# A change to a kernel

A Trainium2 kernel in Tile. Each change is traced through the code before it is run; then its result is given, and at the end why.

## The inputs

From the reference program:

~~~python
D_MODEL = 1024
BATCH = 1
SEQ = 1024
DEPTH = 1
CHUNK = 64
D_MIX = D_MODEL
EPS = 1e-6
GM_WIDTH = D_MIX // 4
GM_HEADS = 4
GM_HEAD_DIM = GM_WIDTH // GM_HEADS
GM_BLOCK = 128
CV_WIDTH = D_MIX // 4
CV_KERNEL = 31
DN_WIDTH = D_MIX // 2
DN_HEAD_DIM = 128
DN_HEADS = DN_WIDTH // DN_HEAD_DIM
DN_CONV = 4
D_FF = -(-8 * D_MODEL // (3 * 256)) * 256
SPLIT_SIZES = (GM_WIDTH, GM_WIDTH, CV_WIDTH, CV_WIDTH,
               DN_WIDTH, DN_WIDTH, DN_WIDTH, DN_WIDTH, DN_HEADS, DN_HEADS)
D_PROJ = 2 * GM_WIDTH + 2 * CV_WIDTH + 4 * DN_WIDTH + 2 * DN_HEADS
kernel_name = "hybrid_gmlp_conv_deltanet_block"
_first_inputs = setup_inputs
_narrow_inputs = setup_inputs
~~~

The reference program's inputs, by name, type and shape:

~~~text
x: float32 [1, 1024, 1024]
mix_norm_g: float32 [1, 1024]
w_in: float32 [1, 1024, 3080]
gm_ln_g: float32 [1, 256]
gm_ln_b: float32 [1, 256]
gm_ws: float32 [1, 4, 128, 128]
gm_bs: float32 [1, 4, 128]
cv_dw_w: float32 [1, 31, 256]
cv_dw_b: float32 [1, 256]
cv_ln_g: float32 [1, 256]
cv_ln_b: float32 [1, 256]
dn_conv_w: float32 [1, 4, 1536]
dn_a_log: float32 [1, 4]
dn_dt_bias: float32 [1, 4]
dn_norm_g: float32 [1, 128]
w_out: float32 [1, 1024, 1024]
ffn_norm_g: float32 [1, 1024]
w_gate: float32 [1, 1024, 2816]
w_up: float32 [1, 1024, 2816]
w_down: float32 [1, 2816, 1024]
final_norm_g: float32 [1024]
~~~

## The kernel

This version passes the check below. Parts that the changes do not touch are left out, as marked.

~~~python
from contextlib import ExitStack
import concourse.bass as bass
import concourse.tile as tile
from concourse import mybir
from concourse.masks import make_identity, make_upper_triangular
from concourse._compat import with_exitstack
F32 = mybir.dt.float32
F32R = mybir.dt.float32r
BF16 = mybir.dt.bfloat16
AF = mybir.ActivationFunctionType
ALU = mybir.AluOpType
PSUM = bass.MemoryType.PSUM
DRAM = bass.MemoryType.DRAM
P = 128
T = 1024
D = 1024
H = 512
KT = 8
NC = 8
NH = 4
EPS = 1e-6
NEG = -1e30
FT = 22
GROUPS = [4, 4, 4, 4, 4, 2]
V_MIXG, V_FFNG, V_FING = 0, 8, 16
V_DWB, V_LNG, V_LNB, V_NG, V_BS = 24, 26, 28, 30, 31
V_CONV, V_DW = 35, 83
V_ALL = 145
@with_exitstack
def tile_kernel(ctx: ExitStack, tc: tile.TileContext, xT, xtok, wt, wub, wv, wout, wg, wu, wd, wdl,
                vecs, rows, wsT, out):
    nc = tc.nc
    PE, ACT, DVE, POOL = nc.tensor, nc.scalar, nc.vector, nc.gpsimd
    const = ctx.enter_context(tc.tile_pool(name="const", bufs=1))
# ... lines 35 to 41 stand in the diff
    paux = ctx.enter_context(tc.tile_pool(name="paux", bufs=4, space=PSUM))
    def dt(name, dtype=F32):
        return dp.tile([P, H], dtype, tag="d", name=name)
    def d3(name, dtype=F32):
        return dp.tile([P, NH, P], dtype, tag="d", name=name)
    def c4(name, shape):
        return c4p.tile(shape, F32, tag="c4", name=name)
    def mm_ps(name):
        return pmm.tile([P, H], F32, tag="mm", name=name)
    def aux3(name):
        return paux.tile([P, NH, P], F32, tag="aux", name=name)
    def aux(name):
        return paux.tile([P, H], F32, tag="aux", name=name)
    def f32(ap):
        return ap.bitcast(F32)
    def split(src, name):
        hi, lo = dt(f"{name}_h", F32R), dt(f"{name}_l", F32R)
        ACT.copy(hi, src)
        DVE.tensor_tensor(lo, src, f32(hi), op=ALU.subtract)
        return hi, lo
    vec = const.tile([P, V_ALL], F32, name="vec")
    nc.sync.dma_start(vec, vecs)
    ident = const.tile([P, P], F32, name="ident")
    make_identity(nc, ident)
    identb = const.tile([P, P], BF16, name="identb")
    DVE.tensor_copy(identb, ident)
    tri = const.tile([P, P], F32, name="tri")
    make_upper_triangular(nc, tri, val=1.0, diag=True)
    maskneg = const.tile([P, P], BF16, name="maskneg")
    mtmp = const.tile([P, P], F32, name="mtmp")
    POOL.memset(mtmp, 0.0)
    POOL.affine_select(out=mtmp, in_=mtmp, compare_op=ALU.is_ge, fill=NEG, base=0,
                       pattern=[[1, P]], channel_multiplier=-1)
    DVE.tensor_copy(maskneg, mtmp)
    ones = const.tile([P, P], F32, name="ones")
# ... lines 77 to 90 stand in the diff
            ACT.activation(hi, s, AF.Copy, scale=vec[:, V_MIXG + kt:V_MIXG + kt + 1])
# ... lines 92 to 136 stand in the diff
            for a, b in ((hi, xh), (hi, xl), (lo, xh)):
                for hf in range(2):
                    PE.matmul(ps[hf], lhsT=a[:, kt * P:(kt + 1) * P], rhs=b[kt][hf],
                              start=(kt == 0 and a is hi and b is xh), stop=(kt == KT - 1 and a is lo))
# ... lines 141 to 147 stand in the diff
        w = lambda m: vec[:, V_CONV + 4 * ct + m:V_CONV + 4 * ct + m + 1]
        DVE.tensor_scalar(acc, pre[:, 1:1 + T], w(0), None, op0=ALU.mult)
# ... lines 150 to 175 stand in the diff
    for c in range(NC):
        hf, i = divmod(c, NH)
        ps = mm_ps(f"pu{c}")
        for kt in range(KT):
            hi, lo = wparts[kt // 3]
            o = (kt % 3) * 264
            for a, b in ((xh, hi), (xl, hi), (xh, lo)):
                PE.matmul(ps[:, 0:264], lhsT=a[kt][hf][:, i * P:(i + 1) * P], rhs=b[:, o:o + 264],
# ... lines 184 to 238 stand in the diff
    DVE.scalar_tensor_tensor(az, z, -1.0, z, op0=ALU.mult, op1=ALU.max)
    e = const.tile([P, NC, NH], F32, name="e")
    ACT.activation(e, az, AF.Exp, scale=-1.0)
    s1 = const.tile([P, NC, NH], F32, name="s1")
    DVE.tensor_scalar(s1, e, 2.0, None, op0=ALU.add)
    DVE.reciprocal(s1, s1)
    DVE.tensor_tensor(s1, s1, e, op=ALU.mult)
    s2 = const.tile([P, NC, NH], F32, name="s2")
    DVE.tensor_tensor(s2, s1, s1, op=ALU.mult)
    pl = const.tile([P, NC, NH], F32, name="pl")
    DVE.tensor_scalar(pl, s2, 1.0 / 19, None, op0=ALU.mult)
    for m in (17, 15, 13, 11, 9, 7, 5, 3):
        DVE.scalar_tensor_tensor(pl, pl, 1.0 / m, s2, op0=ALU.add, op1=ALU.mult)
    DVE.scalar_tensor_tensor(pl, pl, 1.0, s1, op0=ALU.add, op1=ALU.mult)
    DVE.tensor_scalar(z, z, 0.0, None, op0=ALU.max)
    DVE.scalar_tensor_tensor(pl, pl, 2.0, z, op0=ALU.mult, op1=ALU.add)
    ea = const.tile([P, NH], F32, name="ea")
    ACT.activation(ea, rowb[:, 512:516], AF.Exp)
    la = const.tile([P, NC, NH], F32, name="la")
    DVE.scalar_tensor_tensor(la, pl, -1.0, ea[:, None, :].to_broadcast([P, NC, NH]), op0=ALU.mult, op1=ALU.mult)
    beta = const.tile([P, NC, NH], F32, name="beta")
# ... lines 260 to 272 stand in the diff
    ngam = const.tile([P, NC, NH], F32, name="ngam")
    DVE.tensor_scalar(ngam, gps[:, 0], -1.0, None, op0=ALU.mult)
    ekd = const.tile([P, NC, NH], F32, name="ekd")
    DVE.tensor_tensor(ekd, gps[:, 1], ngam, op=ALU.add)
    ACT.activation(ekd, ekd, AF.Exp)
    egl = const.tile([P, NC, NH], F32, name="egl")
    ACT.activation(egl, gps[:, 1], AF.Exp)
# ... lines 280 to 287 stand in the diff
        hf, i = divmod(c, NH)
        cs = slice(i * P, (i + 1) * P)
        pa = aux3(f"grow{c}")
        for h in range(NH):
            PE.matmul(pa[:, h], lhsT=la[:, c, h:h + 1].to_broadcast([P, P]), rhs=tri, start=(h == 0), stop=False,
                      skip_group_check=True)
        eg = d3(f"eg{c}")
        ACT.activation(eg, pa, AF.Exp)
        PE.matmul(pa, lhsT=identb, rhs=maskneg[:, None, :].to_broadcast([P, NH, P]), start=False, stop=True,
                  skip_group_check=True)
        DT = d3(f"DT{c}")
        for h in range(NH):
            ACT.activation(DT[:, h], pa[:, h], AF.Exp, bias=ngam[:, c, h:h + 1])
        pk = aux3(f"kk{c}")
        for h in range(NH):
            PE.matmul(pk[:, h], lhsT=kh[hf][:, h, cs], rhs=kh[hf][:, h, cs], start=True, stop=True)
        lt = d3(f"lt{c}")
        for h in range(NH):
            DVE.scalar_tensor_tensor(lt[:, h], pk[:, h], bk[:, c, h:h + 1], DT[:, h], op0=ALU.mult, op1=ALU.mult)
        nc.sync.dma_start(LTd[c], lt)
        for b in range(4):
            bs = slice(b * 32, (b + 1) * 32)
            p0 = c * 16 + b * 4
            nc.sync.dma_start(blk[p0:p0 + 4], LTd[c, bs, :, bs].rearrange("j h i -> h j i"))
        pq = aux3(f"qk{c}")
        for h in range(NH):
            PE.matmul(pq[:, h], lhsT=kh[hf][:, h, cs], rhs=qh[hf][:, h, cs], start=True, stop=True)
        DVE.tensor_tensor(DT, pq, DT, op=ALU.mult)
        nc.sync.dma_start(QKd[c], DT)
        POOL.tensor_tensor(qh[hf][:, :, cs], qh[hf][:, :, cs], eg, op=ALU.mult)
# ... lines 318 to 333 stand in the diff
        ACT.activation(acc, acc, AF.Silu)
        for hf in range(2):
            pt = aux3(f"vt{h}{hf}")
            for i in range(NH):
                c = hf * NH + i
# ... lines 339 to 401 stand in the diff
        if c < NC - 1:
            pS = aux3(f"S{c}")
            for h in range(NH):
                PE.matmul(pS[:, h], lhsT=kd[:, h], rhs=u[:, h], start=True, stop=True)
            S = d3(f"Sn{c}")
            if c == 0:
                DVE.tensor_copy(S, pS)
            else:
                for h in range(NH):
                    DVE.scalar_tensor_tensor(S[:, h], So[:, h], egl[:, c, h:h + 1], pS[:, h],
                                             op0=ALU.mult, op1=ALU.add)
        po = aux3(f"o{c}")
        for h in range(NH):
# ... lines 415 to 431 stand in the diff
        g = c4(f"cg{j}", [P, T])
        for hf in range(2):
            hs = slice(hf * H, (hf + 1) * H)
            DVE.tensor_tensor(g[:, hs], pg[hf], rbc[:, hs], op=ALU.mult)
        ACT.activation(g, g, AF.Sigmoid)
        POOL.tensor_tensor(g, g, rbc, op=ALU.mult)
        pa = proj(load_w(wt[j], f"wca{j}"), f"pca{j}")
        y = c4(f"cy{j}", [P, T + 30])
        POOL.memset(y[:, 0:30], 0.0)
# ... lines 441 to 452 stand in the diff
    for c in range(NC):
        hf, i = divmod(c, NH)
        ps = aux(f"cvt{c}")
        for j in range(2):
            PE.transpose(ps[:, j * P:(j + 1) * P], ycv[j][:, c * P:(c + 1) * P], ident)
        ACT.copy(ytk[hf][:, i], ps[:, 0:256])
        st = sp.tile([P, 6], F32, name="st")
        DVE.bn_stats(st, ytk[hf][:, i])
        DVE.bn_aggr(mvc[:, c], st)
    rstd_of(cr, mvc, "c")
    for c in range(NC):
# ... lines 464 to 471 stand in the diff
            y = dt(f"ybt{j}{hf}")
# ... lines 473 to 486 stand in the diff
        mix = []
        for kt in range(4):
            t = dt(f"yab{kt}{hf}")
# ... lines 490 to 501 stand in the diff
            if n % 4 == 0:
                x1[hf][n // 4] = kqp.tile([P, NH, H], F32, tag="kq", name=f"x1{hf}{n}")
            hi, lo = load_w(wout[n], f"wo{hf}{n}")
            xr = dt(f"xr{hf}{n}")
            nc.sync.dma_start(xr, xT[n, :, hf * H:(hf + 1) * H])
            ps = mm_ps(f"po{hf}{n}")
            for kt in range(KT):
                mh, ml = mix[kt]
                for a, b in ((hi, mh), (hi, ml), (lo, mh)):
                    PE.matmul(ps, lhsT=a[:, kt * P:(kt + 1) * P], rhs=b,
                              start=(kt == 0 and a is hi and b is mh), stop=(kt == KT - 1 and a is lo))
            dst = x1[hf][n // 4][:, n % 4]
            DVE.tensor_tensor(dst, ps, xr, op=ALU.add)
            if n == 0:
                ACT.activation(acc, dst, AF.Square)
            else:
                ACT.activation(xr, dst, AF.Square)
                POOL.tensor_tensor(acc, acc, xr, op=ALU.add)
        ps = aux(f"ssx{hf}")
        PE.matmul(ps, lhsT=ones, rhs=acc, start=True, stop=True)
        ACT.activation(acc, ps, AF.Sqrt, bias=epsc, scale=1.0 / D)
        DVE.reciprocal(acc, acc)
        for n in range(KT):
            t = dt(f"h2{hf}{n}")
            DVE.scalar_tensor_tensor(t, x1[hf][n // 4][:, n % 4], vec[:, V_FFNG + n:V_FFNG + n + 1], acc,
                                     op0=ALU.mult, op1=ALU.mult)
            h2[n][hf] = split(t, f"h2s{hf}{n}")
    def gate_up(f, hf, wgt, wut):
        pss = []
        for hi, lo in (wgt, wut):
            ps = mm_ps(f"ff{f}{hf}")
            for kt in range(KT):
                mh, ml = h2[kt][hf]
                for a, b in ((hi, mh), (hi, ml), (lo, mh)):
                    PE.matmul(ps, lhsT=a[:, kt * P:(kt + 1) * P], rhs=b,
                              start=(kt == 0 and a is hi and b is mh), stop=(kt == KT - 1 and a is lo))
            pss.append(ps)
        s = dt(f"fs{f}{hf}")
        ACT.activation(s, pss[0], AF.Silu)
        DVE.tensor_tensor(s, s, pss[1], op=ALU.mult)
        return split(s, f"ff{f}{hf}")
    f0 = 0
    for gi, gn in enumerate(GROUPS):
        last = gi == len(GROUPS) - 1
        ff = {}
        for fp in range(f0, f0 + gn):
            ws = (load_w(wg[fp], f"wg{fp}"), load_w(wu[fp], f"wu{fp}"))
            for hf in range(2):
                ff[fp, hf] = gate_up(fp, hf, *ws)
        if not last:
            for n2 in range(4):
                hi, lo = load_w(wd[gi, n2], f"wd{gi}{n2}")
                for n in (2 * n2, 2 * n2 + 1):
                    for hf in range(2):
                        ps = mm_ps(f"pd{gi}{n}{hf}")
                        for k in range(gn):
                            o = ((n % 2) * gn + k) * P
                            fh, fl = ff[f0 + k, hf]
                            for a, b in ((hi, fh), (hi, fl), (lo, fh)):
                                PE.matmul(ps, lhsT=a[:, o:o + P], rhs=b, start=(k == 0 and a is hi and b is fh),
                                          stop=(k == gn - 1 and a is lo))
                        dst = x1[hf][n // 4][:, n % 4]
                        DVE.tensor_tensor(dst, ps, dst, op=ALU.add)
        else:
            wl = [load_w(wdl[i], f"wdl{i}") for i in range(2)]
            for hf in range(2):
                acc = dt(f"sqf{hf}")
                for n in range(KT):
                    hi, lo = wl[n // 4]
                    ps = mm_ps(f"pd{gi}{n}{hf}")
                    for k in range(gn):
                        o = ((n % 4) * gn + k) * P
                        fh, fl = ff[f0 + k, hf]
                        for a, b in ((hi, fh), (hi, fl), (lo, fh)):
                            PE.matmul(ps, lhsT=a[:, o:o + P], rhs=b, start=(k == 0 and a is hi and b is fh),
                                      stop=(k == gn - 1 and a is lo))
                    dst = x1[hf][n // 4][:, n % 4]
                    DVE.tensor_tensor(dst, ps, dst, op=ALU.add)
                    if n == 0:
                        ACT.activation(acc, dst, AF.Square)
                    else:
                        t = dt(f"sqt{hf}{n}")
                        ACT.activation(t, dst, AF.Square)
                        POOL.tensor_tensor(acc, acc, t, op=ALU.add)
                ps = aux(f"ssf{hf}")
                PE.matmul(ps, lhsT=ones, rhs=acc, start=True, stop=True)
                ACT.activation(acc, ps, AF.Sqrt, bias=epsc, scale=1.0 / D)
                DVE.reciprocal(acc, acc)
                for n in range(KT):
                    t = dt(f"out{hf}{n}")
                    DVE.scalar_tensor_tensor(t, x1[hf][n // 4][:, n % 4], vec[:, V_FING + n:V_FING + n + 1], acc,
                                             op0=ALU.mult, op1=ALU.mult)
                    nc.sync.dma_start(out[n * P:(n + 1) * P, hf * H:(hf + 1) * H], t)
        f0 += gn
def _layout(np, i):
    def c(a):
        return np.ascontiguousarray(a)
    def tiles(w):
        k, n = w.shape
        return c(w.reshape(k // P, P, n // P, P).transpose(2, 1, 0, 3)).reshape(n // P, P, k)
    def col(a):
        return c(a.reshape(-1, P).T)
    x = i["x"][0]
    w = i["w_in"][0]
    ub = np.concatenate([w[:, 0:256], w[:, 3072:3080]], axis=1).reshape(KT, P, 264).transpose(1, 0, 2)
    wub = np.zeros((3, P, 1024), np.float32)
    for g, (a, b) in enumerate(((0, 3), (3, 6), (6, 8))):
        wub[g, :, 0:(b - a) * 264] = ub[:, a:b].reshape(P, -1)
    wv = c(w[:, 256:512].reshape(2, 4, P, 256).transpose(0, 2, 1, 3)).reshape(2, P, 1024)
    d = i["w_down"][0]
    d5 = d[0:20 * P].reshape(5, 4, P, 4, 2, P)
    wd = c(d5.transpose(0, 3, 2, 4, 1, 5)).reshape(5, 4, P, 1024)
    dl = d[20 * P:].reshape(2, P, 2, 4, P)
    wdl = c(dl.transpose(2, 1, 3, 0, 4)).reshape(2, P, 1024)
    conv = i["dn_conv_w"][0].reshape(4, 12, P).transpose(2, 1, 0).reshape(P, 48)
    dw = i["cv_dw_w"][0].reshape(31, 2, P).transpose(2, 1, 0).reshape(P, 62)
    vecs = np.concatenate([col(i["mix_norm_g"][0]), col(i["ffn_norm_g"][0]), col(i["final_norm_g"]),
                           col(i["cv_dw_b"][0]), col(i["cv_ln_g"][0]), col(i["cv_ln_b"][0]),
                           col(i["dn_norm_g"][0]), c(i["gm_bs"][0].T), conv, dw], axis=1)
    rows = np.concatenate([i["gm_ln_g"][0], i["gm_ln_b"][0], i["dn_a_log"][0], i["dn_dt_bias"][0]])[None]
    return {
        "xT": c(x.T).reshape(KT, P, T), "xtok": c(x).reshape(NC, P, D),
        "wt": tiles(w[:, 512:3072]), "wub": wub, "wv": wv, "wout": tiles(i["w_out"][0]),
        "wg": tiles(i["w_gate"][0]), "wu": tiles(i["w_up"][0]), "wd": wd, "wdl": wdl,
        "vecs": c(vecs), "rows": c(rows), "wsT": c(i["gm_ws"][0].transpose(2, 0, 1)),
    }
def kernel(**inputs):
# ... lines 629 to 635 left out
    for name, a in _layout(_np, {k: _np.asarray(v) for k, v in inputs.items()}).items():
        arrays[f"in_{name}_dram"] = a
        args.append(nc.dram_tensor(f"in_{name}_dram", a.shape, _mybir.dt.from_np(a.dtype), kind="ExternalInput").ap())
    args.append(nc.dram_tensor("out_0_dram", (D, T), F32, kind="ExternalOutput").ap())
# ... lines 640 to 642 left out
    return _np.ascontiguousarray(r.results[0]["out_0_dram"].T).reshape(1, T, D)
~~~

## The check

Each version is built for the chip and then run in the instruction-level simulator with its race detector on. The run must end, and the outputs must be finite and agree with the reference within bounds. A version can fail by a data race, a semaphore race, a deadlock, NaN or inf, wrong values, a read of memory that it has not written, or a refusal by the build. The simulator fills memory that was never written with NaN and refuses most reads of bytes that still belong to an earlier tile. Tile gives a tile its slot at its first write; tiles of one tag take their slots in the order in which the code first writes them, while other ready work may be reordered; a deadlock over slots is found when the kernel is built.

## Change 1, to the kernel above

~~~diff
--- before.py
+++ after.py
@@ -35,7 +35,7 @@
     wp = ctx.enter_context(tc.tile_pool(name="wp", bufs=3))
     kqp = ctx.enter_context(tc.tile_pool(name="kqp", bufs=4))
     c4p = ctx.enter_context(tc.tile_pool(name="c4p", bufs=6))
-    dp = ctx.enter_context(tc.tile_pool(name="dp", bufs=50))
+    dp = ctx.enter_context(tc.tile_pool(name="dp", bufs=48))
     sp = ctx.enter_context(tc.tile_pool(name="sp", bufs=2))
     dram = ctx.enter_context(tc.tile_pool(name="dram", bufs=1, space=DRAM))
     pmm = ctx.enter_context(tc.tile_pool(name="pmm", bufs=4, space=PSUM))
@@ -77,14 +77,34 @@
     DVE.memset(ones, 1.0)
     epsc = const.tile([P, 1], F32, name="epsc")
     DVE.memset(epsc, EPS)
-    maskA = const.tile([P, P], F32, name="maskA")
-    DVE.memset(maskA, 0.0)
-    DVE.memset(maskA[0:32, 32:64], 1.0)
-    DVE.memset(maskA[64:96, 96:128], 1.0)
     xh, xl = [[None, None] for _ in range(KT)], [[None, None] for _ in range(KT)]
+    def split_w(hi, lo, raw):
+        ACT.copy(hi, raw)
+        DVE.tensor_tensor(lo, raw, f32(hi), op=ALU.subtract)
+    def w_tiles(name):
+        return (wp.tile([P, 1024], F32R, tag="hi", name=f"{name}_h"),
+                wp.tile([P, 1024], F32R, tag="lo", name=f"{name}_l"))
+    def load_w(src, name, n=1024):
+        raw = wp.tile([P, 1024], F32, tag="raw", name=f"{name}_r", bufs=2)
+        hi, lo = w_tiles(name)
+        nc.sync.dma_start(raw[:, 0:n], src)
+        split_w(hi[:, 0:n], lo[:, 0:n], raw[:, 0:n])
+        return hi, lo
+    NS = 3
+    w0 = [w_tiles(f"wk{h}") for h in range(NS)]
+    w0r = [c4(f"wkr{h}", [P, 1024]) for h in range(NS)]
+    ps0 = [[(mm_ps if h < 2 else aux)(f"pk{h}{hf}") for hf in range(2)] for h in range(NS)]
     for kt in range(KT):
+        if kt % 2 == 0:
+            for h in range(NS):
+                ws = slice(kt * P, (kt + 2) * P)
+                nc.sync.dma_start(w0r[h][:, ws], wt[8 + h, :, ws])
         raw = c4(f"xraw{kt}", [P, T])
         nc.sync.dma_start(raw, xT[kt])
+        if kt % 2 == 0:
+            for h in range(NS):
+                ws = slice(kt * P, (kt + 2) * P)
+                split_w(w0[h][0][:, ws], w0[h][1][:, ws], w0r[h][:, ws])
         for hf in range(2):
             hi, lo = dt(f"xh{kt}{hf}", F32R), dt(f"xl{kt}{hf}", F32R)
             s = raw[:, hf * H:(hf + 1) * H]
@@ -92,45 +112,41 @@
             DVE.scalar_tensor_tensor(lo, s, vec[:, V_MIXG + kt:V_MIXG + kt + 1], f32(hi),
                                      op0=ALU.mult, op1=ALU.subtract)
             xh[kt][hf], xl[kt][hf] = hi, lo
-    def load_w(src, name, n=1024):
-        raw = wp.tile([P, 1024], F32, tag="raw", name=f"{name}_r", bufs=2)
-        hi = wp.tile([P, 1024], F32R, tag="hi", name=f"{name}_h")
-        lo = wp.tile([P, 1024], F32R, tag="lo", name=f"{name}_l")
-        nc.sync.dma_start(raw[:, 0:n], src)
-        ACT.copy(hi[:, 0:n], raw[:, 0:n])
-        DVE.tensor_tensor(lo[:, 0:n], raw[:, 0:n], f32(hi[:, 0:n]), op=ALU.subtract)
-        return hi, lo
+        for h in range(NS):
+            hi, lo = w0[h]
+            for a, b in ((hi, xh), (hi, xl), (lo, xh)):
+                for hf in range(2):
+                    PE.matmul(ps0[h][hf], lhsT=a[:, kt * P:(kt + 1) * P], rhs=b[kt][hf],
+                              start=(kt == 0 and a is hi and b is xh), stop=(kt == KT - 1 and a is lo))
     rowb = const.tile([P, 520], F32, name="rowb")
     wsm = const.tile([P, NH, P], F32, name="wsm")
     r = const.tile([P, NC], F32, name="r")
     rbc = const.tile([P, T], F32, name="rbc")
-    def token_scale():
-        row1 = const.tile([1, 520], F32, name="row1")
-        nc.sync.dma_start(row1, rows)
-        POOL.partition_broadcast(rowb, row1, channels=P)
-        nc.sync.dma_start(wsm, wsT)
-        for h in range(NH):
-            POOL.affine_select(out=wsm[:, h], in_=wsm[:, h], compare_op=ALU.is_ge, fill=0.0, base=0,
-                               pattern=[[1, P]], channel_multiplier=-1)
-        ss = const.tile([P, NC], F32, name="ss")
-        for c in range(NC):
-            xt = c4(f"xtok{c}", [P, T])
-            nc.sync.dma_start(xt, xtok[c])
-            if c % 2:
-                ACT.activation(xt, xt, AF.Square, accum_out=ss[:, c:c + 1])
-            else:
-                DVE.scalar_tensor_tensor(xt, xt, 1.0, xt, op0=ALU.mult, op1=ALU.mult,
-                                         accum_out=ss[:, c:c + 1])
-        rt = const.tile([P, NC], F32, name="rt")
-        ACT.activation(rt, ss, AF.Sqrt, bias=epsc, scale=1.0 / D)
-        DVE.reciprocal(r, rt)
-        for hf in range(2):
-            ps = aux3(f"rb{hf}")
-            for i in range(NH):
-                c = hf * NH + i
-                PE.matmul(ps[:, i], lhsT=r[:, c:c + 1].to_broadcast([P, P]), rhs=ident, start=True, stop=True)
-            DVE.tensor_copy(rbc[:, hf * H:(hf + 1) * H], ps.rearrange("p a b -> p (a b)"))
-    def proj(wtile, name, xs=None):
+    row1 = const.tile([1, 520], F32, name="row1")
+    ss = const.tile([P, NC], F32, name="ss")
+    for c in range(NC):
+        xt = c4(f"xtok{c}", [P, T])
+        nc.sync.dma_start(xt, xtok[c])
+        if c % 2:
+            ACT.activation(xt, xt, AF.Square, accum_out=ss[:, c:c + 1])
+        else:
+            DVE.scalar_tensor_tensor(xt, xt, 1.0, xt, op0=ALU.mult, op1=ALU.mult, accum_out=ss[:, c:c + 1])
+    rt = const.tile([P, NC], F32, name="rt")
+    ACT.activation(rt, ss, AF.Sqrt, bias=epsc, scale=1.0 / D)
+    DVE.reciprocal(r, rt)
+    for hf in range(2):
+        ps = aux3(f"rb{hf}")
+        for i in range(NH):
+            c = hf * NH + i
+            PE.matmul(ps[:, i], lhsT=r[:, c:c + 1].to_broadcast([P, P]), rhs=ident, start=True, stop=True)
+        DVE.tensor_copy(rbc[:, hf * H:(hf + 1) * H], ps.rearrange("p a b -> p (a b)"))
+    nc.sync.dma_start(row1, rows)
+    POOL.partition_broadcast(rowb, row1, channels=P)
+    nc.sync.dma_start(wsm, wsT)
+    for h in range(NH):
+        POOL.affine_select(out=wsm[:, h], in_=wsm[:, h], compare_op=ALU.is_ge, fill=0.0, base=0,
+                           pattern=[[1, P]], channel_multiplier=-1)
+    def proj(wtile, name):
         hi, lo = wtile
         ps = [mm_ps(f"{name}_{hf}") for hf in range(2)]
         for kt in range(KT):
@@ -141,7 +157,7 @@
         return ps
     def conv4(ps, ct, name):
         pre = c4(f"pre{name}", [P, T + 4])
-        DVE.memset(pre[:, 0:4], 0.0)
+        POOL.memset(pre[:, 0:4], 0.0)
         for hf in range(2):
             DVE.tensor_tensor(pre[:, 4 + hf * H:4 + (hf + 1) * H], ps[hf], rbc[:, hf * H:(hf + 1) * H], op=ALU.mult)
         acc = c4(f"acc{name}", [P, T])
@@ -150,26 +166,24 @@
         for m in range(1, 4):
             DVE.scalar_tensor_tensor(acc, pre[:, 1 + m:1 + m + T], w(m), acc, op0=ALU.mult, op1=ALU.add)
         return acc
+    kh = [kqp.tile([P, NH, H], F32, tag="kq", name=f"k{i}") for i in range(2)]
     qh = [kqp.tile([P, NH, H], F32, tag="kq", name=f"q{i}") for i in range(2)]
-    kh = [kqp.tile([P, NH, H], F32, tag="kq", name=f"k{i}") for i in range(2)]
     sums = const.tile([P, 2, NC, NH], F32, name="sums")
-    def qk_head(h, which):
+    def qk_head(ps, h, which):
         dst = (qh, kh)[which]
-        ps = proj(load_w(wt[4 + 4 * which + h], f"w{which}{h}"), f"p{which}{h}")
-        if which == 0 and h == 0:
-            token_scale()
         acc = conv4(ps, 4 * which + h, f"{which}{h}")
-        pss = paux.tile([P, NC], F32, tag="aux", name=f"pss{which}{h}")
         for hf in range(2):
             ACT.activation(dst[hf][:, h], acc[:, hf * H:(hf + 1) * H], AF.Silu)
-            sq = dt(f"sq{which}{h}{hf}")
-            ACT.activation(sq, dst[hf][:, h], AF.Square)
+            pt = aux3(f"sqt{which}{h}{hf}")
             for i in range(NH):
-                c = hf * NH + i
-                PE.matmul(pss[:, c:c + 1], lhsT=sq[:, i * P:(i + 1) * P], rhs=ones[:, 0:1], start=True, stop=True)
-        DVE.tensor_scalar(sums[:, which, :, h], pss, EPS, None, op0=ALU.add)
-    for h in range(NH):
-        qk_head(h, 0)
+                PE.transpose(pt[:, i], dst[hf][:, h, i * P:(i + 1) * P], ident)
+            for i in range(NH):
+                junk = sp.tile([P, P], BF16, name="junk")
+                ACT.activation(junk, pt[:, i], AF.Square, accum_out=sums[:, which, hf * NH + i, h:h + 1])
+    for h in range(NS):
+        qk_head(ps0[h], h, 1)
+    for h in range(NS, NH):
+        qk_head(proj(load_w(wt[8 + h], f"wk{h}"), f"pk{h}"), h, 1)
     ba = const.tile([P, NC, 8], F32, name="ba")
     ug = [c4(f"ug{i}", [P, NH, 256]) for i in range(2)]
     wparts = [load_w(wub[i, :, 0:n * 264], f"wub{i}", n * 264) for i, n in enumerate((3, 3, 2))]
@@ -184,55 +198,6 @@
                           start=(kt == 0 and a is xh and b is hi), stop=(kt == KT - 1 and b is lo))
         ACT.activation(ug[hf][:, i], ps[:, 0:256], AF.Gelu, scale=r[:, c:c + 1])
         DVE.tensor_scalar(ba[:, c], ps[:, 256:264], r[:, c:c + 1], None, op0=ALU.mult)
-    wparts = [load_w(wv[i], f"wv{i}") for i in range(2)]
-    vg = [c4(f"vg{i}", [P, NH, 256]) for i in range(2)]
-    mv = const.tile([P, NC, 2], F32, name="mv")
-    for c in range(NC):
-        hf, i = divmod(c, NH)
-        ps = mm_ps(f"pv{c}")
-        for kt in range(KT):
-            hi, lo = wparts[kt // 4]
-            o = (kt % 4) * 256
-            for a, b in ((xh, hi), (xl, hi), (xh, lo)):
-                PE.matmul(ps[:, 0:256], lhsT=a[kt][hf][:, i * P:(i + 1) * P], rhs=b[:, o:o + 256],
-                          start=(kt == 0 and a is xh and b is hi), stop=(kt == KT - 1 and b is lo))
-        ACT.activation(vg[hf][:, i], ps[:, 0:256], AF.Gelu, scale=r[:, c:c + 1])
-        st = sp.tile([P, 6], F32, name="st")
-        DVE.bn_stats(st, vg[hf][:, i])
-        DVE.bn_aggr(mv[:, c], st)
-    def rstd_of(dst, mvt, name):
-        t = const.tile([P, NC], F32, name=f"sd{name}")
-        ACT.activation(t, mvt[:, :, 1], AF.Sqrt, bias=epsc)
-        DVE.reciprocal(dst, t)
-    gr = const.tile([P, NC], F32, name="gr")
-    rstd_of(gr, mv, "g")
-    for c in range(NC):
-        hf, i = divmod(c, NH)
-        DVE.tensor_scalar(vg[hf][:, i], vg[hf][:, i], mv[:, c, 0:1], gr[:, c:c + 1],
-                          op0=ALU.subtract, op1=ALU.mult)
-    for hf in range(2):
-        POOL.tensor_tensor(vg[hf], vg[hf], rowb[:, None, 0:256].to_broadcast([P, NH, 256]), op=ALU.mult)
-        POOL.tensor_tensor(vg[hf], vg[hf], rowb[:, None, 256:512].to_broadcast([P, NH, 256]), op=ALU.add)
-    for h in range(NH):
-        cs = slice(h * 64, (h + 1) * 64)
-        ps = aux(f"sp{h}").rearrange("p (n d) -> p n d", d=64)
-        for hf in range(2):
-            PE.matmul(ps[:, hf * NH:(hf + 1) * NH], lhsT=wsm[:, h], rhs=vg[hf][:, :, cs], start=True, stop=True)
-        for hf in range(2):
-            DVE.scalar_tensor_tensor(ug[hf][:, :, cs], ps[:, hf * NH:(hf + 1) * NH],
-                                     vec[:, V_BS + h:V_BS + h + 1], ug[hf][:, :, cs],
-                                     op0=ALU.add, op1=ALU.mult)
-    yab = dram.tile([4, 2, P, H], F32, name="yab")
-    for kt in range(2):
-        for hf in range(2):
-            ps = aux3(f"ya{kt}{hf}")
-            for i in range(NH):
-                PE.transpose(ps[:, i], ug[hf][:, i, kt * P:(kt + 1) * P], ident)
-            y = dt(f"yat{kt}{hf}")
-            ACT.copy(y, ps.rearrange("p a b -> p (a b)"))
-            nc.sync.dma_start(yab[kt, hf], y)
-    for h in range(NH):
-        qk_head(h, 1)
     z = const.tile([P, NC, NH], F32, name="z")
     DVE.tensor_tensor(z, ba[:, :, 4:8], rowb[:, None, 516:520].to_broadcast([P, NC, NH]), op=ALU.add)
     az = const.tile([P, NC, NH], F32, name="az")
@@ -260,13 +225,13 @@
     ACT.activation(beta, ba[:, :, 0:4], AF.Exp, scale=-1.0)
     DVE.tensor_scalar(beta, beta, 1.0, None, op0=ALU.add)
     DVE.reciprocal(beta, beta)
+    ssk = const.tile([P, NC, NH], F32, name="ssk")
+    DVE.tensor_scalar(ssk, sums[:, 1], EPS, None, op0=ALU.add)
     bk = const.tile([P, NC, NH], F32, name="bk")
-    DVE.reciprocal(bk, sums[:, 1])
+    DVE.reciprocal(bk, ssk)
     DVE.tensor_tensor(bk, bk, beta, op=ALU.mult)
     sk = const.tile([P, NC, NH], F32, name="sk")
-    ACT.activation(sk, sums[:, 1], AF.Sqrt)
-    qadd = const.tile([P, NC, NH], F32, name="qadd")
-    DVE.tensor_scalar(qadd, sums[:, 0], EPS * P, None, op0=ALU.mult)
+    ACT.activation(sk, ssk, AF.Sqrt)
     gps = paux.tile([P, 2, NC, NH], F32, tag="aux", name="gps")
     PE.matmul(gps[:, 0], lhsT=tri, rhs=la, start=True, stop=True)
     PE.matmul(gps[:, 1], lhsT=ones, rhs=la, start=True, stop=True)
@@ -280,8 +245,13 @@
     neg = const.tile([P, NC, NH], F32, name="neg")
     ACT.activation(neg, gps[:, 0], AF.Exp)
     DVE.tensor_scalar(neg, neg, -1.0, None, op0=ALU.mult)
+    for h in range(NH):
+        qk_head(proj(load_w(wt[4 + h], f"wq{h}"), f"pq{h}"), h, 0)
+    qadd = const.tile([P, NC, NH], F32, name="qadd")
+    DVE.tensor_scalar(qadd, sums[:, 0], EPS, EPS * P, op0=ALU.add, op1=ALU.mult)
     LTd = dram.tile([NC, P, NH, P], F32, name="LTd")
     QKd = dram.tile([NC, P, NH, P], F32, name="QKd")
+    VSd = dram.tile([NC, P, NH, P], F32, name="VSd")
     Md = dram.tile([P, 32, 32], F32, name="Md")
     blk = c4("blk", [P, 32, 32])
     for c in range(NC):
@@ -318,16 +288,15 @@
     mb = c4("mb", [P, 32, 32])
     POOL.memset(mb, 0.0)
     POOL.memset(mb.rearrange("p a b -> p (a b)")[:, 0:1024:33], 1.0)
-    mt = c4("mt", [P, 32, 32])
+    mt = const.tile([P, 256], F32, name="mt")
     for j in range(31):
         n = 31 - j
         w = j + 1
-        tmp = mt.rearrange("p a b -> p (a b)")[:, 0:n * w].rearrange("p (a b) -> p a b", b=w)
+        tmp = mt[:, 0:n * w].rearrange("p (a b) -> p a b", b=w)
         DVE.tensor_tensor(tmp, blk[:, j, j + 1:32].unsqueeze(2).to_broadcast([P, n, w]),
                           mb[:, j:j + 1, 0:w].to_broadcast([P, n, w]), op=ALU.mult)
         DVE.tensor_tensor(mb[:, j + 1:32, 0:w], mb[:, j + 1:32, 0:w], tmp, op=ALU.subtract)
     nc.sync.dma_start(Md, mb)
-    vs = [[None, None] for _ in range(NH)]
     for h in range(NH):
         ps = proj(load_w(wt[12 + h], f"wv_{h}"), f"pv_{h}")
         acc = conv4(ps, 8 + h, f"v{h}")
@@ -339,63 +308,84 @@
                 PE.transpose(pt[:, i], acc[:, c * P:(c + 1) * P], ident)
             t = d3(f"vs{h}{hf}")
             DVE.tensor_tensor(t, pt, sk[:, hf * NH:(hf + 1) * NH, h:h + 1].to_broadcast([P, NH, P]), op=ALU.mult)
-            vs[h][hf] = t
-    on = []
-    S = None
-    for c in range(NC):
+            nc.sync.dma_start(VSd[hf * NH:(hf + 1) * NH, :, h].rearrange("c p v -> p c v"), t)
+    Wb = [const.tile([P, NH, 64], F32, name=f"Wb{i}") for i in range(2)]
+    for i in range(2):
+        POOL.memset(Wb[i], 0.0)
+    def prep(c):
         hf, i = divmod(c, NH)
         cs = slice(i * P, (i + 1) * P)
-        M, MT, lt, qk = d3(f"M{c}"), d3(f"MT{c}"), d3(f"ltr{c}"), d3(f"qkr{c}")
+        M, MT, lt = d3(f"M{c}"), d3(f"MT{c}"), d3(f"ltr{c}")
         POOL.memset(M, 0.0)
         nc.sync.dma_start(lt, LTd[c])
-        nc.sync.dma_start(qk, QKd[c])
         for b in range(4):
             bs = slice(b * 32, (b + 1) * 32)
             p0 = c * 16 + b * 4
             nc.sync.dma_start(M[bs, :, bs], Md[p0:p0 + 4].rearrange("h i j -> i h j"))
+        qk, vs = d3(f"qkr{c}"), d3(f"vsr{c}")
+        nc.sync.dma_start(vs, VSd[c])
+        nc.sync.dma_start(qk, QKd[c])
         DVE.transpose(MT.rearrange("p a b -> p (a b)"), M.rearrange("p a b -> p (a b)"))
-        lta = d3(f"lta{c}")
-        POOL.tensor_tensor(lta, lt, maskA[:, None, :].to_broadcast([P, NH, P]), op=ALU.mult)
+        q4 = lambda t: t.rearrange("p h (a b c) -> p h a b c", a=2, b=2)
+        MTs = q4(MT)[:, :, :, 1]
+        W = Wb[c % 2]
         pw = aux3(f"pw{c}")
         for h in range(NH):
-            PE.matmul(pw[:, h], lhsT=lta[:, h], rhs=M[:, h], start=True, stop=True)
-        W = d3(f"W{c}")
-        ACT.copy(W, pw)
+            for b in range(2):
+                j0 = b * 64
+                PE.matmul(pw[0:32, h, b * 32:b * 32 + 32], lhsT=lt[j0:j0 + 32, h, j0 + 32:j0 + 64],
+                          rhs=M[j0:j0 + 32, h, j0:j0 + 32], start=True, stop=True)
+        ACT.copy(W[32:64, :, 0:32], pw[0:32, :, 0:32])
+        ACT.copy(W[96:128, :, 32:64], pw[0:32, :, 32:64])
         pm = aux3(f"pm{c}")
         for h in range(NH):
-            PE.matmul(pm[:, h], lhsT=MT[:, h], rhs=W[:, h], start=True, stop=True)
-        DVE.tensor_tensor(M, M, pm, op=ALU.subtract)
+            PE.matmul(pm[0:32, h, 0:32], lhsT=MT[32:64, h, 32:64], rhs=W[32:64, h, 0:32], start=True, stop=True)
+        DVE.tensor_scalar(M[32:64, :, 0:32], pm[0:32, :, 0:32], -1.0, None, op0=ALU.mult)
         pm = aux3(f"pmt{c}")
         for h in range(NH):
-            PE.matmul(pm[:, h], lhsT=W[:, h], rhs=MT[:, h], start=True, stop=True)
-        DVE.tensor_tensor(MT, MT, pm, op=ALU.subtract)
+            PE.matmul(pm[0:64, h, 0:64], lhsT=W[:, h], rhs=MTs[:, h], start=True, stop=True)
+        DVE.tensor_scalar(MT[0:32, :, 32:64], pm[0:32, :, 0:32], -1.0, None, op0=ALU.mult)
+        DVE.tensor_scalar(MT[64:96, :, 96:128], pm[32:64, :, 32:64], -1.0, None, op0=ALU.mult)
         pw = aux3(f"pw2{c}")
         for h in range(NH):
-            PE.matmul(pw[:, h, 0:64], lhsT=lt[0:64, h], rhs=M[0:64, h, 0:64], start=True, stop=True)
-        ACT.copy(W[64:128, :, 0:64], pw[64:128, :, 0:64])
+            PE.matmul(pw[0:64, h, 0:64], lhsT=lt[0:64, h, 64:128], rhs=M[0:64, h, 0:64], start=True, stop=True)
+        W2 = sp.tile([P, NH, 64], F32, name="W2")
+        ACT.copy(W2[64:128], pw[0:64, :, 0:64])
         pm = aux3(f"pm2{c}")
         for h in range(NH):
-            PE.matmul(pm[0:64, h, 0:64], lhsT=W[64:128, h, 0:64], rhs=MT[64:128, h, 64:128], start=True, stop=True)
-        ACT.activation(MT[0:64, :, 64:128], pm[0:64, :, 0:64], AF.Copy, scale=-1.0)
+            PE.matmul(pm[0:64, h, 0:64], lhsT=W2[64:128, h], rhs=MT[64:128, h, 64:128], start=True, stop=True)
+        DVE.tensor_scalar(MT[0:64, :, 64:128], pm[0:64, :, 0:64], -1.0, None, op0=ALU.mult)
         pk = aux3(f"kt{c}")
         for h in range(NH):
             PE.transpose(pk[:, h], kh[hf][:, h, cs], ident)
         kd = d3(f"kd{c}")
         DVE.tensor_tensor(kd, pk, ekd[:, c].unsqueeze(2).to_broadcast([P, NH, P]), op=ALU.mult)
-        if c == 0:
-            rhs = [vs[h][hf][:, i] for h in range(NH)]
-        else:
+        return MT, qk, vs, kd
+    OTd = dram.tile([NH, 2, P, H], F32, name="OTd")
+    so = const.tile([P, NC, NH], F32, name="so")
+    rr = const.tile([P, NC, NH], F32, name="rr")
+    on = []
+    S = None
+    ready = prep(0)
+    for c in range(NC):
+        hf, i = divmod(c, NH)
+        cs = slice(i * P, (i + 1) * P)
+        MT, qk, vs, kd = ready
+        if c < NC - 1:
+            ready = prep(c + 1)
+        if c > 0:
             pk = aux3(f"ks{c}")
             rt = d3(f"rt{c}")
             for h in range(NH):
                 PE.matmul(pk[:, h], lhsT=kh[hf][:, h, cs], rhs=S[:, h], start=True, stop=True)
             for h in range(NH):
-                DVE.scalar_tensor_tensor(rt[:, h], pk[:, h], neg[:, c, h:h + 1], vs[h][hf][:, i],
+                DVE.scalar_tensor_tensor(rt[:, h], pk[:, h], neg[:, c, h:h + 1], vs[:, h],
                                          op0=ALU.mult, op1=ALU.add)
-            rhs = [rt[:, h] for h in range(NH)]
+        else:
+            rt = vs
         pu = aux3(f"u{c}")
         for h in range(NH):
-            PE.matmul(pu[:, h], lhsT=MT[:, h], rhs=rhs[h], start=True, stop=True)
+            PE.matmul(pu[:, h], lhsT=MT[:, h], rhs=rt[:, h], start=True, stop=True)
         u = d3(f"u{c}")
         DVE.tensor_tensor(u, pu, bk[:, c].unsqueeze(2).to_broadcast([P, NH, P]), op=ALU.mult)
         So = S
@@ -415,17 +405,73 @@
             if c > 0:
                 PE.matmul(po[:, h], lhsT=qh[hf][:, h, cs], rhs=So[:, h], start=True, stop=False)
             PE.matmul(po[:, h], lhsT=qk[:, h], rhs=u[:, h], start=(c == 0), stop=True)
-        so = sp.tile([P, NH], F32, name="so")
-        junk = d3(f"junk{c}")
-        for h in range(NH):
-            ACT.activation(junk[:, h], po[:, h], AF.Square, accum_out=so[:, h:h + 1])
-        rr = sp.tile([P, NH], F32, name="rr")
-        DVE.scalar_tensor_tensor(rr, so, 1.0 / P, qadd[:, c], op0=ALU.mult, op1=ALU.add)
-        ACT.activation(rr, rr, AF.Sqrt)
-        DVE.reciprocal(rr, rr)
         o = d3(f"on{c}")
-        DVE.tensor_tensor(o, po, rr.unsqueeze(2).to_broadcast([P, NH, P]), op=ALU.mult)
+        ACT.copy(o, po)
+        for h in range(NH):
+            junk = sp.tile([P, P], BF16, name="junk")
+            ACT.activation(junk, o[:, h], AF.Square, accum_out=so[:, c, h:h + 1])
         on.append(o)
+        if i == NH - 1:
+            cc = slice(hf * NH, (hf + 1) * NH)
+            DVE.scalar_tensor_tensor(rr[:, cc], so[:, cc], 1.0 / P, qadd[:, cc], op0=ALU.mult, op1=ALU.add)
+            ACT.activation(rr[:, cc], rr[:, cc], AF.Sqrt)
+            DVE.reciprocal(rr[:, cc], rr[:, cc])
+            for c2 in range(hf * NH, (hf + 1) * NH):
+                POOL.tensor_tensor(on[c2], on[c2], rr[:, c2].unsqueeze(2).to_broadcast([P, NH, P]), op=ALU.mult)
+            for h in range(NH):
+                ps = aux3(f"yc{h}{hf}")
+                for i2 in range(NH):
+                    PE.transpose(ps[:, i2], on[hf * NH + i2][:, h], ident)
+                t = dt(f"yct{h}{hf}")
+                ACT.activation(t, ps.rearrange("p a b -> p (a b)"), AF.Copy, scale=vec[:, V_NG:V_NG + 1])
+                nc.sync.dma_start(OTd[h, hf], t)
+    yab = dram.tile([4, 2, P, H], F32, name="yab")
+    def rstd_of(dst, mvt, name):
+        t = const.tile([P, NC], F32, name=f"sd{name}")
+        ACT.activation(t, mvt[:, :, 1], AF.Sqrt, bias=epsc)
+        DVE.reciprocal(dst, t)
+    wparts = [load_w(wv[i], f"wv{i}") for i in range(2)]
+    vg = [c4(f"vg{i}", [P, NH, 256]) for i in range(2)]
+    mv = const.tile([P, NC, 2], F32, name="mv")
+    for c in range(NC):
+        hf, i = divmod(c, NH)
+        ps = mm_ps(f"pv{c}")
+        for kt in range(KT):
+            hi, lo = wparts[kt // 4]
+            o = (kt % 4) * 256
+            for a, b in ((xh, hi), (xl, hi), (xh, lo)):
+                PE.matmul(ps[:, 0:256], lhsT=a[kt][hf][:, i * P:(i + 1) * P], rhs=b[:, o:o + 256],
+                          start=(kt == 0 and a is xh and b is hi), stop=(kt == KT - 1 and b is lo))
+        ACT.activation(vg[hf][:, i], ps[:, 0:256], AF.Gelu, scale=r[:, c:c + 1])
+        st = sp.tile([P, 6], F32, name="st")
+        DVE.bn_stats(st, vg[hf][:, i])
+        DVE.bn_aggr(mv[:, c], st)
+    gr = const.tile([P, NC], F32, name="gr")
+    rstd_of(gr, mv, "g")
+    for c in range(NC):
+        hf, i = divmod(c, NH)
+        DVE.tensor_scalar(vg[hf][:, i], vg[hf][:, i], mv[:, c, 0:1], gr[:, c:c + 1],
+                          op0=ALU.subtract, op1=ALU.mult)
+    for hf in range(2):
+        POOL.tensor_tensor(vg[hf], vg[hf], rowb[:, None, 0:256].to_broadcast([P, NH, 256]), op=ALU.mult)
+        POOL.tensor_tensor(vg[hf], vg[hf], rowb[:, None, 256:512].to_broadcast([P, NH, 256]), op=ALU.add)
+    for h in range(NH):
+        cs = slice(h * 64, (h + 1) * 64)
+        ps = aux(f"sp{h}").rearrange("p (n d) -> p n d", d=64)
+        for hf in range(2):
+            PE.matmul(ps[:, hf * NH:(hf + 1) * NH], lhsT=wsm[:, h], rhs=vg[hf][:, :, cs], start=True, stop=True)
+        for hf in range(2):
+            DVE.scalar_tensor_tensor(ug[hf][:, :, cs], ps[:, hf * NH:(hf + 1) * NH],
+                                     vec[:, V_BS + h:V_BS + h + 1], ug[hf][:, :, cs],
+                                     op0=ALU.add, op1=ALU.mult)
+    for kt in range(2):
+        for hf in range(2):
+            ps = aux3(f"ya{kt}{hf}")
+            for i in range(NH):
+                PE.transpose(ps[:, i], ug[hf][:, i, kt * P:(kt + 1) * P], ident)
+            y = dt(f"yat{kt}{hf}")
+            ACT.copy(y, ps.rearrange("p a b -> p (a b)"))
+            nc.sync.dma_start(yab[kt, hf], y)
     ycv = []
     for j in range(2):
         pg = proj(load_w(wt[2 + j], f"wcg{j}"), f"pcg{j}")
@@ -441,12 +487,23 @@
         for hf in range(2):
             hs = slice(hf * H, (hf + 1) * H)
             DVE.tensor_tensor(y[:, 30 + hf * H:30 + (hf + 1) * H], pa[hf], g[:, hs], op=ALU.mult)
+        ycv.append(y)
+    SGd = dram.tile([NH, 2, P, H], F32, name="SGd")
+    for h in range(NH):
+        ps = proj(load_w(wt[16 + h], f"wg_{h}"), f"pg_{h}")
+        for hf in range(2):
+            t = dt(f"sg{h}{hf}")
+            DVE.tensor_tensor(t, ps[hf], rbc[:, hf * H:(hf + 1) * H], op=ALU.mult)
+            ACT.activation(t, t, AF.Silu)
+            nc.sync.dma_start(SGd[h, hf], t)
+    for j in range(2):
+        y = ycv[j]
         acc = c4(f"ca{j}", [P, T])
         w = lambda m: vec[:, V_DW + 31 * j + m:V_DW + 31 * j + m + 1]
         DVE.tensor_scalar(acc, y[:, 0:T], w(0), vec[:, V_DWB + j:V_DWB + j + 1], op0=ALU.mult, op1=ALU.add)
         for m in range(1, 31):
             DVE.scalar_tensor_tensor(acc, y[:, m:m + T], w(m), acc, op0=ALU.mult, op1=ALU.add)
-        ycv.append(acc)
+        ycv[j] = acc
     mvc = const.tile([P, NC, 2], F32, name="mvc")
     cr = const.tile([P, NC], F32, name="cr")
     ytk = [c4(f"ytk{i}", [P, NH, 256]) for i in range(2)]
@@ -464,8 +521,8 @@
         hf, i = divmod(c, NH)
         DVE.tensor_scalar(ytk[hf][:, i], ytk[hf][:, i], mvc[:, c, 0:1], cr[:, c:c + 1],
                           op0=ALU.subtract, op1=ALU.mult)
-    for j in range(2):
-        for hf in range(2):
+    for hf in range(2):
+        for j in range(2):
             ps = aux3(f"cvb{j}{hf}")
             for i in range(NH):
                 PE.transpose(ps[:, i], ytk[hf][:, i, j * P:(j + 1) * P], ident)
@@ -473,14 +530,6 @@
             ACT.activation(y, ps.rearrange("p a b -> p (a b)"), AF.Silu,
                            scale=vec[:, V_LNG + j:V_LNG + j + 1], bias=vec[:, V_LNB + j:V_LNB + j + 1])
             nc.sync.dma_start(yab[2 + j, hf], y)
-    sg = [[None, None] for _ in range(NH)]
-    for h in range(NH):
-        ps = proj(load_w(wt[16 + h], f"wg_{h}"), f"pg_{h}")
-        for hf in range(2):
-            t = dt(f"sg{h}{hf}")
-            DVE.tensor_tensor(t, ps[hf], rbc[:, hf * H:(hf + 1) * H], op=ALU.mult)
-            ACT.activation(t, t, AF.Silu)
-            sg[h][hf] = t
     x1 = [[None, None], [None, None]]
     h2 = [[None, None] for _ in range(KT)]
     for hf in range(2):
@@ -490,12 +539,10 @@
             nc.sync.dma_start(t, yab[kt, hf])
             mix.append(split(t, f"mab{kt}{hf}"))
         for h in range(NH):
-            ps = aux3(f"yc{h}{hf}")
-            for i in range(NH):
-                PE.transpose(ps[:, i], on[hf * NH + i][:, h], ident)
-            t = dt(f"yct{h}{hf}")
-            DVE.scalar_tensor_tensor(t, ps.rearrange("p a b -> p (a b)"), vec[:, V_NG:V_NG + 1], sg[h][hf],
-                                     op0=ALU.mult, op1=ALU.mult)
+            t, g = dt(f"otr{h}{hf}"), dt(f"sgr{h}{hf}")
+            nc.sync.dma_start(t, OTd[h, hf])
+            nc.sync.dma_start(g, SGd[h, hf])
+            DVE.tensor_tensor(t, t, g, op=ALU.mult)
             mix.append(split(t, f"myc{h}{hf}"))
         acc = dt(f"sqa{hf}")
         for n in range(KT):
~~~

### Trace

1. The diff, in order.
 - `dp` goes from 50 to 48 buffers of tag `d`.
 - `maskA` goes. `split_w`, `w_tiles` and the three-head k prologue (`w0`, `w0r`, `ps0`) arrive and touch tags `hi`, `lo`, `c4`, `mm`, `aux`.
 - `token_scale` is inlined.
 - The `conv4` memset moves to POOL. `qk_head` takes `ps`, transposes, and sums squares through `accum_out` into `sums`. k heads now run before q heads.
 - The `vg` and `yab` work and the gating of `ug` move late. `ssk` and `qadd` are rebuilt.
 - `mt` moves to `const` as `[P, 256]`. `VSd`, `OTd` and `SGd` are DRAM round trips.
 - `prep(c)` uses compact `Wb`, `W2`, and is pipelined one chunk ahead.
 - Normalisation by `rr` is batched four chunks at a time.
 - Gate projections move before the depthwise convolution. The mix stage reads `OTd` and `SGd`.

2. PSUM in the prologue: `mm` has 4 slots, taken by `ps0` for h=0,1. `aux` has 4, of which h=2 takes two. `rb0` and `rb1` take the other two and are released by the copies into `rbc`. `conv4` of head 0 then runs and `sqt` uses a freed `aux` slot. The h=3 `proj` waits for the `ps0[0]` pair, which `conv4` frees. This closes.

3. Tag `c4`, 6 slots. `w0r` holds 3 until kt=6 and `xraw` rotates through the other 3. Later `ug` holds 2, `blk` and `mb` 2, and `pre`/`acc` 2, which makes 6. In the vg stage `ug` + `vg` = 4. In the convolution `y0`, `y1`, `ca0`, `ca1` = 4, then `ytk` 2 makes 6. This closes. `mt`: the largest `n * w` is at j=15, 16·16 = 256, exactly its width.

4. Space, bytes per partition.
 - `wp`: 6·4096 + 2·4096 = 32768. `kqp`: 4·8192 = 32768. `c4p`: 24576. `dp`: 48·2048 = 98304. Together 188416.
 - `const`, rounded up to 32 bytes: vec to epsc 3200; rowb, wsm, r, rbc, row1, ss, rt 10400; sums, ba, the [P,8,4] tiles and ea 2592; mt, Wb, so, rr 3328; the small statistics 256. Together 19776.
 - `sp`: 2·(32 + 1024 + 256) = 2624.
 - The sum is 210816. The Trainium skill (SBUF page) leaves about 208 KiB, so about 2,000 remain. It fits. With 50 `d` buffers it would be 214912 and would not.

5. The values of `prep`. `M` is block diagonal, so the 32×32 `DVE.transpose` gives `MT`. `W[32:64, :, 0:32]` is `lt[0:32,32:64]`ᵀ times `M[0:32,0:32]`, and the pair at 64 gives `W[96:128, :, 32:64]`. `MTs` picks columns 32–63 and 96–127. In `pmt`, rows 0–31 by columns 0–31 and rows 32–63 by columns 32–63 are the two wanted blocks. `pw2` reads only `M[0:64, :, 0:64]`, whose lower-left block has been filled. `Wb` is zeroed in full before use and only the same two blocks are rewritten. `W2` is written and read on 64–127 only. The algebra closes. The `pmt` output is 64×64 while `rhs` is `[128, 2, 32]`: the counts agree at 64. Whether the builder insists on equal dims cannot be read from the printed lines.

6. Row tiles in `pw`. For each h, `lhsT=lt[j0:j0 + 32, ...]` starts at partition 0 for b=0 and 64 for b=1. Both outputs go to `pw[0:32, h, ...]`, one bank and quadrant 0. The Trainium skill (PSUM page) says two TensorE writes from different row tiles of one tiling mode into one bank × quadrant collide, and that software must separate them. Tile gives two TensorE instructions queue order only. This is a possible bank conflict when the kernel runs. `pm`, `pw2` and `pm2` each keep a single row tile.

7. Tag `d` in the recurrence. `xh` and `xl` hold 8·2·2 = 32, leaving 16.
 - At c=3, on0–on2 are 3, `ready` is 4 (MT, qk, vs, kd) and S is 1, which makes 8. `prep(4)` adds 6: 14. `M` and `lt` free themselves without later work: 12.
 - Then `rt`, `u`, `Sn3` and `on3` bring it to 16 at most, and `rt` is released after `pu`. It fits.
 - At the hf boundary 4 `on`, 4 `ready` and S make 9, leaving room for `yct`.

8. Tag `d` in the mix stage. At hf=1, `h2` of hf=0 holds 16 and `mix` 16, with `acc` and `xr` two more: 34. The next 16 `h2` tiles come after the last matmul reading `mix`. This fits.

9. Tag `d` in the feed-forward. Does 48 suffice where the kernel had 50?
 - `h2[n][hf] = split(...)` leaves 8·2·2 = 32 tiles. Every later group's `gate_up` reads them, so none is released in group 0.
 - `GROUPS[0]` is 4 and `ff[fp, hf]` keeps a hi and a lo. After (0,0): 34. After (1,1): 40. After (3,0), seven pairs: 46.
 - For (3,1), `s = dt(...)` gets slot 47 at the Silu. In `split`, `ACT.copy(hi, src)` gives `hi` slot 48. `DVE.tensor_tensor(lo, src, f32(hi), ...)` is the first write of `lo` and needs slot 49 while it still reads both `s` and `hi`.
 - With 50 buffers this had one to spare. With 48 there is none.

10. Can reordering free one of the 48? `ff[k, 0]` is complete, so the hf=0 down matmuls could start early.
 - `ff[0, 0]` is read for every n, up to n=7. The `mm` tiles are first written in code order, pd n=0 hf=0, n=0 hf=1, n=1 hf=0 and so on.
 - Each hf=1 tile can begin at k=0 but needs `ff[3, 1]` at k=3, so it stays open. The ones for n=0, 1, 2, 3 fill the 4 `mm` slots, and n=4 cannot start.
 - Tag `hi` also has only 3 buffers, and each `wd` tile stays until its hf=1 reads.
 - So no `ff` tile reaches its last read. `h2` cannot be released either, since group 1's `s` and splits come later in tag `d` than the blocked `lo`. `s` is freed only by the blocked instruction. The wait closes on itself.

11. The remaining places. `yab`, `OTd`, `SGd` and `VSd` are each written in full before they are read: `VSd` for 4 heads × 2 halves, `OTd` at c=3 and c=7, `SGd` for 4·2. `sums[:, 1]` is complete before `ssk`, and `sums[:, 0]` before `qadd`. `qadd` = (sum + EPS)·EPS·P, as before.

12. Weighing. The slot cycle of steps 9 and 10 holds on every schedule: 49 live tiles against 48 buffers, at `lo` of the fourth feed-forward tile's second half. It is met while the kernel is built. The row-tile conflict of step 6 could appear only in a run, after that. The mixed-shape operand of step 5 is the remaining doubt. The forecast is a deadlock over slots of tag `d`.

Verdict before the run: it deadlocks (chance of passing: 3 in 100).

### Result

The version deadlocked.

~~~text
DeadlockException: Deadlock detected!
Tile wd03_h_5361 (needed by I-5364, InstTensorCopy from kernel.py::82) is waiting for a slot of tag 'hi' of pool 'wp' (bufs=3); all of that tag's slots are held by wd00_h_5175, wd01_h_5237, wd02_h_5299.
Tile ff31_l_5171 (needed by I-5173, InstTensorTensor from kernel.py::60) is waiting for a slot of tag 'd' of pool 'dp' (bufs=48); all of that tag's slots are held by ff00_h_4735, ff00_l_4736, ff01_h_4792, ff01_l_4793, ff10_h_4861, ff10_l_4862, ff11_h_4918, ff11_l_4919, ff20_h_4987, ff20_l_4988, ff21_h_5044, ff21_l_5045, ff30_h_5113, ff30_l_5114, ff31_h_5170, fs31_5167, h2s00_h_4222, h2s00_l_4223, h2s01_h_4228, h2s01_l_4229, h2s02_h_4234, h2s02_l_4235, h2s03_h_4240, h2s03_l_4241, h2s04_h_4246, h2s04_l_4247, h2s05_h_4252, h2s05_l_4253, h2s06_h_4258, h2s06_l_4259, h2s07_h_4264, h2s07_l_4265, h2s1 [cut]
Tile wu4_r_5428 (needed by I-5431, InstDMACopy from kernel.py::90) is waiting for a slot of tag 'raw' of pool 'wp' (bufs=2); all of that tag's slots are held by wd03_r_5360, wg4_r_5422.
Tile pd040_5304 (needed by I-5305, InstMatmult from kernel.py::608) is waiting for a slot of tag 'mm' of pool 'pmm' (bufs=4); all of that tag's slots are held by pd001_5194, pd011_5222, pd021_5256, pd031_5284.
If the tiles on a line above must be live at the same time, raise bufs= for their tag or give some of them another tag.
  line 687, in kernel: with _tile.TileContext(nc) as tc:
~~~

## Trying a fix

Steps 9 and 10 found it: `ff31_l_5171` waits on tag 'd' of 'dp' (bufs=48), whose printed, cut holder list includes `fs31_5167` and `ff31_h_5170`. The `wd03`, `wu4` and `pd040` lines follow. Putting the product in PSUM releases `s` before `lo`.

~~~diff
--- before.py
+++ after.py
@@ -586,6 +586,6 @@
         s = dt(f"fs{f}{hf}")
         ACT.activation(s, pss[0], AF.Silu)
-        DVE.tensor_tensor(s, s, pss[1], op=ALU.mult)
-        return split(s, f"ff{f}{hf}")
+        DVE.tensor_tensor(pss[1], s, pss[1], op=ALU.mult)
+        return split(pss[1], f"ff{f}{hf}")
     f0 = 0
     for gi, gn in enumerate(GROUPS):
~~~

`s` is last read by the multiply, so 32 `h2`, 14 earlier `ff`, `hi` and `lo` make exactly 48. A 49th buffer would not fit: `c4` slots follow the 1054-column `y`, adding 768 bytes to step 4's sum. The fp32 product holds its `mm` slot longer, but earlier matmuls never wait on it. A runtime fault hidden by the deadlock is the main risk. Chance of passing: 84 in 100.

The patched version failed with a data race.

~~~text
PsumBankConflict: PSUM bank conflict (core 0): PE WRITE(pw0_2015) and the earlier PE WRITE(pw0_2015) both use PSUM bank 5, partitions 0-31, and nothing orders them: the earlier instruction is PE instruction #1188 and engine PE is only synchronized with PE instructions through #1130. PSUM collision: two Tensor Engine matmuls from different row tiles (stationary operands at SBUF partitions 0 and 64, tiling mode 32x32) write the same PSUM bank quadrant (partitions 0-31 and 0-31) without ordering. The PE array runs different row tiles of one tiling mode concurrently; on trn2 this is NRT error 1004 (PSUM_COLLISION) at 4 or more fp32 columns per matmul and silently wrong sums at 1-2 columns. Order the two with a semaphore wait, or put them on different banks. (neuron-cc's scheduler fences such pairs, in a pass concourse does not run; Tile serializes the accesses to each PSUM bank.)
[cut]
~~~

### A second try, on top of the first

The first fault is gone: the build passed, and the run now shows another fault that the deadlock hid, the one step 6 suspected. `pw0_2015` is `pw` at c=0. For each h, b=0 reads stationary rows from SBUF partition 0 and b=1 from 64, while both write partitions 0-31 of bank 5. The earlier write is PE instruction #1188, and PE is synchronized with its own instructions only through #1130. Disjoint columns do not help, since the two row tiles run concurrently. A repair can keep them in separate banks or put a wait between them. One `aux` tile per b supplies separate banks and leaves the compact products intact. `pm`, `pmt`, `pw2` and `pm2` each use a single row tile, so none needs the same change. The message is cut after its first conflict.

~~~diff
--- before.py
+++ after.py
@@ -330,12 +330,11 @@
         MTs = q4(MT)[:, :, :, 1]
         W = Wb[c % 2]
-        pw = aux3(f"pw{c}")
-        for h in range(NH):
-            for b in range(2):
-                j0 = b * 64
-                PE.matmul(pw[0:32, h, b * 32:b * 32 + 32], lhsT=lt[j0:j0 + 32, h, j0 + 32:j0 + 64],
+        for b in range(2):
+            j0 = b * 64
+            pw = aux3(f"pwa{c}{b}")
+            for h in range(NH):
+                PE.matmul(pw[0:32, h, 0:32], lhsT=lt[j0:j0 + 32, h, j0 + 32:j0 + 64],
                           rhs=M[j0:j0 + 32, h, j0:j0 + 32], start=True, stop=True)
-        ACT.copy(W[32:64, :, 0:32], pw[0:32, :, 0:32])
-        ACT.copy(W[96:128, :, 32:64], pw[0:32, :, 32:64])
+            ACT.copy(W[j0 + 32:j0 + 64, :, b * 32:b * 32 + 32], pw[0:32, :, 0:32])
         pm = aux3(f"pm{c}")
         for h in range(NH):
~~~

Two live tiles never share a bank, and reuse of an `aux` slot waits for its copy, so the row tiles stay apart or ordered. Each copy lands in the same block of `W` as before. The new cost is one more `aux` tile per chunk among 4 slots, released by a copy that needs no new slot. What remains is a later fault that this stop concealed, perhaps in values or tolerance. Chance of passing: 85 in 100.

The patched version passed the check.

The run confirms that 48 `d` buffers suffice once the product stays in PSUM, and that the checker finds no conflict with one `aux` tile per `b`; the patched version was not run on a chip. Both patches cure their faults. They give up some room in PSUM: the product keeps its `mm` slot until `lo` is written, and each chunk takes one more `aux` tile. The printed lines show no other place to mend.

## Why change 1 failed

Every live tile needs its own slot, and tiles of one tag are first written in code order; both come from the check's text. The kernel before the change had 50 slots for the feed-forward's 49 live tiles.

The second fault has its own rule, from the PSUM page of the Trainium skill: matmuls from different row tiles of one tiling mode may run at the same time and must not write one bank and quadrant unordered. The order of the TensorE queue is not enough. Before the change `pw` took whole 128-row operands, `lta[:, h]` and `M[:, h]`, so one row tile wrote each bank. The compact `pw` reads 32 rows at partition 0 and 32 at partition 64, and puts both products in partitions 0-31 of one tile. Two tiles that are live together never share a bank, which is why one tile per `b` is enough.

On a chip. The build stops while the instructions are being ordered, so no program exists and nothing reaches a chip.

The trace in hindsight. Steps 9 and 10 decided the first result, and step 6 foresaw the fault that showed once the deadlock was gone. False: step 4 gives `c4p` 24576 bytes, 6·4096. A tag's slots take the size of its largest tile, here `y = c4(f"cy{j}", [P, T + 30])`, 4216 bytes and 4224 padded, so `c4p` takes 25344. The sum is then 211584, which leaves about 1,200, and 50 `d` buffers would give 215680; the conclusion that 48 fit and 50 do not stands, and 49 would not fit either. The doubt of step 5 is settled: the `MTs` operand was built, and the patched version, which keeps it, passed with right values.

To carry over. When a change lowers `bufs` of a shared tag, count the live tiles at every stage that uses the tag, unchanged ones too, including the source and first half of the last `split` while its second half waits for a slot. When it cuts matmul operands down to part of the partitions, compare their start partitions for each PSUM bank and quadrant that they write.
